# Early release of the gain vectors from the parameter transposes, and a reordered first-chunk start-up on ScalarE and VectorE

A Trainium2 kernel in raw Bass, reviewed for correctness before it was run.

## The reference

~~~python
import jax, jax.numpy as jnp
from jax import lax
import numpy as np
D_MODEL = 1024
BATCH = 1
SEQ = 1024
DEPTH = 1
DEC_BATCH = 8
DEC_SEQ = 4
PAST_LEN = 8192
PAGE_SIZE = 128
D_MIX = D_MODEL
D_CONV = D_MIX // 2
D_LRU = D_MIX - D_CONV
CONV_GROUPS = 8
LRU_HEADS = 8
LRU_HEAD_DIM = D_LRU // LRU_HEADS
CONV_WIDTH = 31
LRU_CONV_WIDTH = 4
LRU_C = 8.0
D_FF = 2816
D_PLE = 256
D_IN = 2 * D_CONV + 2 * D_LRU
EPS = 1e-6
FFN_RES_WEIGHT = 0.5
kernel_name = "hymba_conformer_rglru_macaron_step"
def rmsnorm(x, g):
    xf = x.astype(jnp.float32)
    y = xf * lax.rsqrt(jnp.mean(xf * xf, axis=-1, keepdims=True) + EPS)
    return (y * g.astype(jnp.float32)).astype(x.dtype)
def swiglu_ffn(x, w_gu, w_down):
    gu = x @ w_gu
    gate, up = jnp.split(gu, 2, axis=-1)
    return (jax.nn.silu(gate) * up) @ w_down
def causal_dwconv(xp, w, b):
    c = xp.shape[-1]
    y = lax.conv_general_dilated(xp, w[:, None, :].astype(xp.dtype), window_strides=(1,),
                                 padding='VALID', dimension_numbers=('NWC', 'WIO', 'NWC'),
                                 feature_group_count=c)
    return y + b
def lru_combine(left, right):
    a_l, b_l = left
    a_r, b_r = right
    return a_l * a_r, a_r * b_l + b_r
def mixer_block(x, conv_buf, lconv_buf, h0, pre_g, post_g, w_in, conv_w, conv_b, conv_norm_g,
                lru_conv_w, lru_conv_b, lru_wa, lru_ba, lru_wx, lru_bx, lru_lambda, w_out):
    bsz, t, _ = x.shape
    h = rmsnorm(x, pre_g)
    u = h @ w_in
    u_val, u_glu, u_x, u_gelu = jnp.split(u, [D_CONV, 2 * D_CONV, 2 * D_CONV + D_LRU], axis=-1)
    g = u_val * jax.nn.sigmoid(u_glu)
    gp = jnp.concatenate([conv_buf.astype(g.dtype), g], axis=1)
    c = causal_dwconv(gp, conv_w, conv_b)
    c = jax.nn.silu(rmsnorm(c, conv_norm_g))
    new_conv_buf = gp[:, -(CONV_WIDTH - 1):, :]
    xp = jnp.concatenate([lconv_buf.astype(u_x.dtype), u_x], axis=1)
    xc = causal_dwconv(xp, lru_conv_w, lru_conv_b)
    new_lconv_buf = xp[:, -(LRU_CONV_WIDTH - 1):, :]
    xh = xc.reshape(bsz, t, LRU_HEADS, LRU_HEAD_DIM)
    r = jax.nn.sigmoid(jnp.einsum('bthi,hij->bthj', xh, lru_wa).reshape(bsz, t, D_LRU) + lru_ba)
    i_g = jax.nn.sigmoid(jnp.einsum('bthi,hij->bthj', xh, lru_wx).reshape(bsz, t, D_LRU) + lru_bx)
    log_a = -LRU_C * r.astype(jnp.float32) * jax.nn.softplus(-lru_lambda.astype(jnp.float32))
    a = jnp.exp(log_a)
    bterm = jnp.sqrt(-jnp.expm1(2.0 * log_a)) * (i_g * xc).astype(jnp.float32)
    bterm = bterm.at[:, 0, :].add(a[:, 0, :] * h0.astype(jnp.float32))
    _, hs = lax.associative_scan(lru_combine, (a, bterm), axis=1)
    h_last = hs[:, -1, :].astype(h0.dtype)
    yb = hs.astype(x.dtype) * jax.nn.gelu(u_gelu)
    out = jnp.concatenate([c, yb], axis=-1) @ w_out
    return x + rmsnorm(out, post_g), new_conv_buf, new_lconv_buf, h_last
def decoder_layer(x, p, conv_buf, lconv_buf, h0, l,
                  ffn1_pre_g, ffn1_post_g, ffn1_w_gu, ffn1_w_down,
                  mix_pre_g, mix_post_g, w_in, conv_w, conv_b, conv_norm_g,
                  lru_conv_w, lru_conv_b, lru_wa, lru_ba, lru_wx, lru_bx, lru_lambda, w_out,
                  ffn2_pre_g, ffn2_post_g, ffn2_w_gu, ffn2_w_down,
                  ple_norm_g, ple_w_gate, ple_w_proj, ple_post_g):
    x = x + FFN_RES_WEIGHT * rmsnorm(swiglu_ffn(rmsnorm(x, ffn1_pre_g[l]), ffn1_w_gu[l], ffn1_w_down[l]),
                                     ffn1_post_g[l])
    x, cb, lcb, hl = mixer_block(x, conv_buf, lconv_buf, h0, mix_pre_g[l], mix_post_g[l], w_in[l],
                                 conv_w[l], conv_b[l], conv_norm_g[l], lru_conv_w[l], lru_conv_b[l],
                                 lru_wa[l], lru_ba[l], lru_wx[l], lru_bx[l], lru_lambda[l], w_out[l])
    x = x + FFN_RES_WEIGHT * rmsnorm(swiglu_ffn(rmsnorm(x, ffn2_pre_g[l]), ffn2_w_gu[l], ffn2_w_down[l]),
                                     ffn2_post_g[l])
    gate = jax.nn.sigmoid(rmsnorm(x, ple_norm_g[l]) @ ple_w_gate[l])
    e = p @ ple_w_proj[l]
    x = x + rmsnorm(gate * e, ple_post_g[l])
    return x, cb, lcb, hl
def setup_inputs(seed: int = 0) -> dict:
    key = jax.random.key(seed)
    ks = iter(jax.random.split(key, 40))
    f32 = jnp.float32
    def nrm(shape, scale):
        return jax.random.normal(next(ks), shape, f32) * scale
    def gain(shape):
        return 1.0 + 0.05 * jax.random.normal(next(ks), shape, f32)
    x_prompt = nrm((BATCH, SEQ, D_MODEL), 1.0)
    x_sample = nrm((DEC_BATCH, DEC_SEQ, D_MODEL), 1.0)
    cache_conv = nrm((DEPTH, DEC_BATCH, CONV_WIDTH - 1, D_CONV), 0.5)
    state_lru_conv = nrm((DEPTH, DEC_BATCH, LRU_CONV_WIDTH - 1, D_LRU), 0.5)
    state_lru_h = nrm((DEPTH, DEC_BATCH, D_LRU), 0.5)
    p_prompt = nrm((DEPTH, BATCH, SEQ, D_PLE), 1.0)
    p_sample = nrm((DEPTH, DEC_BATCH, DEC_SEQ, D_PLE), 1.0)
    u = jax.random.uniform(next(ks), (DEPTH, D_LRU), f32, minval=0.9, maxval=0.999)
    a0 = u ** (1.0 / LRU_C)
    lru_lambda = jnp.log(a0) - jnp.log1p(-a0)
    return {
        "x_prompt": x_prompt, "x_sample": x_sample,
        "cache_conv": cache_conv, "state_lru_conv": state_lru_conv, "state_lru_h": state_lru_h,
        "p_prompt": p_prompt, "p_sample": p_sample,
        "ffn1_pre_g": gain((DEPTH, D_MODEL)), "ffn1_post_g": gain((DEPTH, D_MODEL)),
        "ffn1_w_gu": nrm((DEPTH, D_MODEL, 2 * D_FF), D_MODEL ** -0.5),
        "ffn1_w_down": nrm((DEPTH, D_FF, D_MODEL), D_FF ** -0.5),
        "mix_pre_g": gain((DEPTH, D_MODEL)), "mix_post_g": gain((DEPTH, D_MODEL)),
        "w_in": nrm((DEPTH, D_MODEL, D_IN), D_MODEL ** -0.5),
        "conv_w": nrm((DEPTH, CONV_WIDTH, D_CONV), CONV_WIDTH ** -0.5),
        "conv_b": nrm((DEPTH, D_CONV), 0.01),
        "conv_norm_g": gain((DEPTH, D_CONV)),
        "lru_conv_w": nrm((DEPTH, LRU_CONV_WIDTH, D_LRU), LRU_CONV_WIDTH ** -0.5),
        "lru_conv_b": nrm((DEPTH, D_LRU), 0.01),
        "lru_wa": nrm((DEPTH, LRU_HEADS, LRU_HEAD_DIM, LRU_HEAD_DIM), LRU_HEAD_DIM ** -0.5),
        "lru_ba": nrm((DEPTH, D_LRU), 0.01),
        "lru_wx": nrm((DEPTH, LRU_HEADS, LRU_HEAD_DIM, LRU_HEAD_DIM), LRU_HEAD_DIM ** -0.5),
        "lru_bx": nrm((DEPTH, D_LRU), 0.01),
        "lru_lambda": lru_lambda,
        "w_out": nrm((DEPTH, D_MIX, D_MODEL), D_MIX ** -0.5),
        "ffn2_pre_g": gain((DEPTH, D_MODEL)), "ffn2_post_g": gain((DEPTH, D_MODEL)),
        "ffn2_w_gu": nrm((DEPTH, D_MODEL, 2 * D_FF), D_MODEL ** -0.5),
        "ffn2_w_down": nrm((DEPTH, D_FF, D_MODEL), D_FF ** -0.5),
        "ple_norm_g": gain((DEPTH, D_MODEL)),
        "ple_w_gate": nrm((DEPTH, D_MODEL, D_MODEL), D_MODEL ** -0.5),
        "ple_w_proj": nrm((DEPTH, D_PLE, D_MODEL), D_PLE ** -0.5),
        "ple_post_g": gain((DEPTH, D_MODEL)),
    }
def reference(x_prompt, x_sample, cache_conv, state_lru_conv, state_lru_h, p_prompt, p_sample,
              ffn1_pre_g, ffn1_post_g, ffn1_w_gu, ffn1_w_down,
              mix_pre_g, mix_post_g, w_in, conv_w, conv_b, conv_norm_g,
              lru_conv_w, lru_conv_b, lru_wa, lru_ba, lru_wx, lru_bx, lru_lambda, w_out,
              ffn2_pre_g, ffn2_post_g, ffn2_w_gu, ffn2_w_down,
              ple_norm_g, ple_w_gate, ple_w_proj, ple_post_g):
    dt = x_prompt.dtype
    xp, xs = x_prompt, x_sample
    conv_p, lconv_p, h_p = [], [], []
    conv_s, lconv_s, h_s = [], [], []
    for l in range(DEPTH):
        zc = jnp.zeros((BATCH, CONV_WIDTH - 1, D_CONV), dt)
        zl = jnp.zeros((BATCH, LRU_CONV_WIDTH - 1, D_LRU), dt)
        zh = jnp.zeros((BATCH, D_LRU), state_lru_h.dtype)
        xp, cb, lcb, hl = decoder_layer(
            xp, p_prompt[l], zc, zl, zh, l,
            ffn1_pre_g, ffn1_post_g, ffn1_w_gu, ffn1_w_down,
            mix_pre_g, mix_post_g, w_in, conv_w, conv_b, conv_norm_g,
            lru_conv_w, lru_conv_b, lru_wa, lru_ba, lru_wx, lru_bx, lru_lambda, w_out,
            ffn2_pre_g, ffn2_post_g, ffn2_w_gu, ffn2_w_down,
            ple_norm_g, ple_w_gate, ple_w_proj, ple_post_g)
        conv_p.append(cb); lconv_p.append(lcb); h_p.append(hl)
        xs, cb, lcb, hl = decoder_layer(
            xs, p_sample[l], cache_conv[l], state_lru_conv[l], state_lru_h[l], l,
            ffn1_pre_g, ffn1_post_g, ffn1_w_gu, ffn1_w_down,
            mix_pre_g, mix_post_g, w_in, conv_w, conv_b, conv_norm_g,
            lru_conv_w, lru_conv_b, lru_wa, lru_ba, lru_wx, lru_bx, lru_lambda, w_out,
            ffn2_pre_g, ffn2_post_g, ffn2_w_gu, ffn2_w_down,
            ple_norm_g, ple_w_gate, ple_w_proj, ple_post_g)
        conv_s.append(cb); lconv_s.append(lcb); h_s.append(hl)
    new_conv_p = jnp.stack(conv_p)
    new_lru_conv_p = jnp.stack(lconv_p)
    new_lru_h_p = jnp.stack(h_p)
    new_conv_s = jnp.stack(conv_s)
    new_lru_conv_s = jnp.stack(lconv_s)
    new_lru_h_s = jnp.stack(h_s)
    return (xp, xs, new_conv_p, new_lru_conv_p, new_lru_h_p, new_conv_s, new_lru_conv_s, new_lru_h_s)
_drawn_inputs = setup_inputs
def setup_inputs(seed=0):
    import zlib
    import numpy as np
    out = dict(_drawn_inputs(seed))
    spreads = {}
    factors = {'conv_b': 5.181,
     'lru_ba': 21.346,
     'lru_bx': 8.0,
     'ffn2_pre_g': 2.842,
     'ffn2_post_g': 4.067,
     'ple_norm_g': 19.666,
     'ple_post_g': 2.958}
    for name, (base, spread) in spreads.items():
        noise = np.random.default_rng([zlib.crc32(name.encode()), seed]).standard_normal(out[name].shape)
        drawn = base * np.exp(spread * noise) if base else spread * noise
        out[name] = __import__('jax').numpy.asarray(drawn.astype(out[name].dtype))
    for name, factor in factors.items():
        out[name] = (out[name] * factor).astype(out[name].dtype)
    return out
~~~

## The kernel before

This version passed the check below.

Parts that the change does not touch are left out, as marked.

~~~python
from contextlib import ExitStack
import concourse.bass as bass
from concourse import mybir
F32 = mybir.dt.float32
F32R = mybir.dt.float32r
ALU = mybir.AluOpType
ACT = mybir.ActivationFunctionType
P = 128
D = 1024
KT = D // P
FF = 2816
NJ = 4
PLE = 256
PT = PLE // P
SEQ, NB, DEC = 1024, 8, 4
TOK = SEQ + NB * DEC
NC = 3
C = TOK // NC
LAST = SEQ - 2 * C
CW, LW = 31, 4
CH, LH = CW - 1, LW - 1
BLK = 32
NBLK = 2 * NB + 1 + SEQ // BLK
NOUT = NBLK - 1
CG = 8
CSLOT = BLK // CG
EPS = 1e-6
LINE = 64
A_LINES = ((2, 2), (2, 2), (2, 2))
WD_LINES = (0, 0)
G = 2
NI = FF // P // G
WIDE = 256
HALF = KT * WIDE // 2
PAIRS = KT // 2
SQ = 3
BANKS = 6
STEP = NC * (2 * G + KT)
VECTORS = [("ffn1_pre_g", 8), ("ffn1_post_g", 8), ("mix_pre_g", 8), ("mix_post_g", 8),
# ... lines 40 to 42 left out
ROW = {}
for _name, _n in VECTORS:
    ROW[_name] = sum(n for _, n in VECTORS[:len(ROW)])
NROWS = sum(n for _, n in VECTORS)
OUT_UNITS = ((0, 1, 2, 3), (2, 3, 4, 5), (4, 5, 6, 7))
def out_tiles(c):
    return [2 * (n % 4) + t for n in OUT_UNITS[c] for t in range(2)]
PLE_SEQ = [(c, n) for c in range(NC) for n in OUT_UNITS[c]]
def ring_plan():
# ... lines 52 to 62 left out
    put_x(0, range(4))
    put("params")
    put_x(0, range(4, KT))
    for c in range(NC):
# ... lines 67 to 118 left out
NORMS = ([("pre1", c, KT) for c in range(NC)]
# ... lines 120 to 124 left out
NORM = {(n, c): i for i, (n, c, _) in enumerate(NORMS)}
TILES = [t for _, _, t in NORMS]
BEHIND = [i for i, (n, _, _) in enumerate(NORMS) if not n.startswith("pre")]
SEAM, SEAM_POST = NORM["pre2", 1], NORM["post1", 2]
# ... lines 129 to 138 left out
SQ_AT = {im: n for n, im in enumerate(square_order())}
ADD_AT = {im: n for n, im in enumerate(im for im in square_order() if im[1])}
CHAIN = list(range(len(NORMS)))
CHAIN[NORM["pre3", 0]], CHAIN[NORM["post2", 1]] = NORM["post2", 1], NORM["pre3", 0]
CHAIN[SEAM], CHAIN[SEAM_POST] = SEAM_POST, SEAM
POS = {i: n for n, i in enumerate(CHAIN)}
UNIT_SLOTS = {(2, 4): 0, (2, 5): 1, **{(3, n): 2 + n for n in range(6)}}
PAIR_SLOTS = ((None, None), (8, 9), (None, 10), (11, 12), (None, 13), (14, 15))
# ... lines 147 to 181 left out
RING, RING_N = ring_plan()
AUX = aux_plan()
WIDE0 = {"ffn1": 0, "mix": 2 * NI, "ffn2": 2 * NI + 16, "ple": 4 * NI + 16}
N_WIDE = WIDE0["ple"] + 8
# ... lines 186 to 193 left out
EARLY = 5
AHEAD = 5
# ... lines 196 to 211 left out
def build(nc, a, out):
    ctx = ExitStack()
    with ctx:
# ... lines 215 to 241 left out
        sq, sq_at, _ = place("sq", [P, SQ, C])
        ident_r = tile("ident", [P, P], F32R)
        ident = ident_r[:, :].bitcast(F32)
        ones = tile("ones", [P, 2])
        params = tile("params", [P, 3 * P])
        half_g = tile("half_g", [P, 2 * KT])
        eps_t = tile("eps_t", [P, 1])
# ... lines 249 to 263 left out
        x_in8 = place("x_in8", [P, 1, D], offset=wd_at + 4096)[0]
        rows = place("rows", [P, 3 * P], offset=wd_at)[0]
        st_rows = place("st_rows", [P, NJ * P], offset=wd_at + 4 * 3 * P)[0]
        p_in, _, e = place("p_in", [P, 3 * NC, PLE], offset=tmp_at)
# ... lines 268 to 315 left out
        toep_dram = nc.dram_tensor("toeplitz", (NJ * P, 2, BLK, BLK), F32, kind="Internal").ap()
        ps = ctx.enter_context(nc.psum_tensor("ps", [P, BANKS, 512], F32))
        ps_aux = ctx.enter_context(nc.psum_tensor("ps_aux", [P, 2, 512], F32))
# ... lines 319 to 347 left out
        def vec(name, k):
            return params[:, ROW[name] + k:ROW[name] + k + 1]
        def gt(j):
            return (gt_even, gt_odd, gt_even, gt_last)[j]
# ... lines 352 to 355 left out
        def st_in(j, r0, r1):
            return params[:, 2 * P + 32 * j + r0:2 * P + 32 * j + r1]
        def sem(name):
            return ctx.enter_context(nc.semaphore(name))
# ... lines 360 to 395 left out
        cache_in = [sem(f"cache_in{b}") for b in range(2)]
        toep_in = [sem(f"toep_in{b}") for b in range(2)]
        gt_done = sem("gt_done")
        conv_back = sem("conv_back")
        gate_in = sem("gate_in")
        gate_zero = sem("gate_zero")
        vg_half = sem("vg_half")
        gsrc_zero = sem("gsrc_zero")
        gw_hi_done = sem("gw_hi_done")
        gw_lo_done = sem("gw_lo_done")
        xc_done = sem("xc_done")
        xc_hi_done = sem("xc_hi_done")
        xc_lo_done = sem("xc_lo_done")
        lru_act = sem("lru_act")
        lru_gain = sem("lru_gain")
        lru_sqrt = sem("lru_sqrt")
        scan_done = sem("scan_done")
        gelu_done = sem("gelu_done")
        yb_done = sem("yb_done")
        yb_hi_done = sem("yb_hi_done")
        yb_lo_done = sem("yb_lo_done")
        cn_done = sem("cn_done")
        cn_silu = sem("cn_silu")
        yc_lo_done = sem("yc_lo_done")
        conv_out = [sem(f"conv_out{j}") for j in range(NJ)]
        states_out = sem("states_out")
        p_read = sem("p_read")
        pt_hi = sem("pt_hi")
        gate_sig = sem("gate_sig")
        y_fin = sem("y_fin")
        y_gain = sem("y_gain")
        last_rows = sem("last_rows")
        y_out = [sem(f"y_out{c}") for c in range(NC)]
        block = ctx.enter_context(nc.Block())
        gu_src = [a[f"ffn{f}_w_gu"][0].rearrange("(k p) (s i n) -> s i p k n", p=P, s=2, n=WIDE)
                  for f in (1, 2)]
        down_src = [a[f"ffn{f}_w_down"][0].rearrange("(i t p) n -> i p t n", t=G, p=P)
                    for f in (1, 2)]
        win_src = a["w_in"][0].rearrange("(k p) (u n) -> u p k n", p=P, n=WIDE)
        wout_src = a["w_out"][0].rearrange("(k p) (u n) -> u p k n", p=P, n=WIDE)
        pg_src = a["ple_w_gate"][0].rearrange("(k p) (u n) -> u p k n", p=P, n=WIDE)
        IN_UNITS = [0, 2, 1, 3, 4, 5, 6, 7]
        def wide_src(v):
            if v < WIDE0["mix"]:
                return gu_src[0][v % 2, v // 2]
            if v < WIDE0["mix"] + 8:
                return win_src[IN_UNITS[v - WIDE0["mix"]]]
            if v < WIDE0["ffn2"]:
                return wout_src[(v - WIDE0["mix"]) % 4]
            if v < WIDE0["ple"]:
                v -= WIDE0["ffn2"]
                return gu_src[1][v % 2, v // 2]
            return pg_src[(v - WIDE0["ple"]) % 4]
        def wide_gain(v):
            if v < WIDE0["mix"]:
                return "ffn1_pre_g"
            if v < WIDE0["mix"] + 8:
                return "mix_pre_g"
            if v < WIDE0["ffn2"]:
                return None
            return "ffn2_pre_g" if v < WIDE0["ple"] else "ple_norm_g"
        def wide_last_use(v):
            if v < WIDE0["mix"] or WIDE0["ffn2"] <= v < WIDE0["ple"]:
                f = int(v >= WIDE0["ffn2"])
                v -= WIDE0["ffn2"] if f else 0
# ... lines 461 to 482 left out
        def load_rows(eng, half):
            for name, n in VECTORS[8 * half:8 * half + 8]:
                src = a[name] if name != "lru_conv_w" else a[name][0]
                eng.dma_start(rows[ROW[name]:ROW[name] + n, 0:P],
                              src.rearrange("a (k p) -> (a k) p", p=P)).then_inc(rows_in, 16)
            if half == 0:
                return
            eng.dma_start(rows[0:CW * NJ, P:2 * P],
                          a["conv_w"][0].rearrange("a (k p) -> (a k) p", p=P)).then_inc(rows_in, 16)
            eng.dma_start(st_rows[0:NB * LH, :],
                          a["state_lru_conv"][0].rearrange("b w n -> (b w) n")).then_inc(rows_in, 16)
            eng.dma_start(st_rows[NB * LH:NB * LH + NB, :], a["state_lru_h"][0]).then_inc(rows_in, 16)
        FIRST = NORM["conv", 0]
        GATED = 2 * FIRST
        LAST_GATED = AUX["i", 11] + 1 - GATED
# ... lines 498 to 619 left out
        def _(eng):
            eng.memset(ident[:, :], 0.0).then_inc(const_ready, 1)
            eng.memset(ones[:, 0:1], 1.0 / (P * KT)).then_inc(const_ready, 1)
            eng.memset(ones[:, 1:2], 1.0 / (P * NJ)).then_inc(const_ready, 1)
            eng.memset(eps_t[:, :], EPS).then_inc(const_ready, 1)
            eng.memset(std[:, 12:15], -0.5).then_inc(const_ready, 1)
            eng.wait_ge(const_ready, 5)
            eng.affine_select(out=ident_r[:, :], in_=ident[:, :], compare_op=ALU.not_equal, fill=1.0,
                              base=0, pattern=[[-1, P]], channel_multiplier=1
                              ).then_inc(const_ready, 1)
# ... lines 630 to 690 left out
        def _(eng):
            def bank(n, ncols=C):
                if n >= BANKS:
                    eng.wait_ge(psum_free, n - BANKS + 1)
                return ps[:, n % BANKS, 0:ncols]
            def bank_at(base_n, off):
                eng.wait_ge(psum_free, base_n + (off - BANKS + 1))
            def passes(dst, wh, wl, xh, xl, first, last):
                eng.matmul(dst, wl, xh, start=first, stop=False)
# ... lines 700 to 745 left out
            def norm_spread(name, c):
# ... lines 747 to 753 left out
                for q in range(3):
                    t0 = min(P * q, C - P)
                    mm = eng.transpose(ps_aux[:, n % 2, t0:t0 + P],
                                       inverse(i)[:, q:q + 1].broadcast_to([P, P]), ident[:, :])
                mm.then_inc(aux_full, 1)
            def down_products(f, i, c, ms=range(KT), mid=None):
                Q = NI * NC * G * f
                eng.wait_ge(a_lo_done, i * (NC * G) + (Q + 2 * c + 2))
                for m in ms:
                    off = down_tile(f, i, c, m)
                    bank_at(i * STEP, off)
                    dst = ps[:, off % BANKS, 0:C]
                    for t in range(G):
                        sl = slice(t * D + m * P, t * D + m * P + P)
# ... lines 768 to 772 left out
            def last_downs(f, mid):
                i, c = NI - 1, NC - 1
                done = i * (NC * G) + NI * NC * G * f + 2 * c
                def half(m, t):
# ... lines 777 to 779 left out
                    sl = slice(t * D + m * P, t * D + m * P + P)
                    mm = passes(ps[:, off % BANKS, 0:C], wd_hi[:, sl], wd_lo[:, sl],
                                a_hi(c, t), a_lo(c, t), t == 0, t == G - 1)
                    if t == G - 1:
# ... lines 784 to 793 left out
            SPECS = [(0, 0), (0, 1), (1, 0), (1, 1)]
            def gate_products(f, i, c, mid=None, ts=range(4)):
                for t in ts:
# ... lines 797 to 801 left out
                    bank_at(i * STEP, off)
                    tile_product(ps[:, off % BANKS, 0:C], s, h, c, mid and (lambda k: mid(c, t, k)),
                                 halves=2 * (WIDE0["ffn2"] + s) if by_half else None)
            def wide_ready(f, i, s):
# ... lines 806 to 833 left out
                def in_downs(m):
                    if m == 0:
                        norm_spread(pre, 0)
                    if m == 3:
                        norm_sum(post, 1)
                    if m == 6:
                        norm_spread(post, 1)
                gate_products(f, i, 0)
                gate_products(f, i, 1, ts=(0,))
                down_ready(f, i)
                down_products(f, i, 0)
                gate_products(f, i, 1, in_gates, (1, 2, 3))
                gate_products(f, i, 2, ts=(0,))
                down_products(f, i, 1)
                gate_products(f, i, 2, in_gates, (1, 2, 3))
                last_downs(f, in_downs)
            def to_features(src, n, c, k):
                dst = bank(n)
                for q in range(3):
                    w = min(P, C - P * q)
                    mm = eng.transpose(dst[:, P * q:P * q + w],
                                       src(3 * c + q)[0:w, k * P:k * P + P], ident[0:w, 0:w])
                mm.then_inc(psum_full, 1)
            def features(c, ks):
                if c < NC:
                    eng.wait_ge(x_read[c], 48 + 16 * (c == 2))
                    for k in ks:
                        to_features(piece, RING["xT", c, k], c, k)
            eng.wait_ge(const_ready, 6)
            features(0, range(4))
            eng.wait_ge(rows_in, 16 * (len(VECTORS) + 3))
            dst = bank(RING["params"], 512)
            eng.transpose(dst[:, 0:NROWS], rows[0:NROWS, 0:P], ident[0:NROWS, 0:NROWS])
            eng.transpose(dst[:, P:P + CW * NJ], rows[0:CW * NJ, P:2 * P],
                          ident[0:CW * NJ, 0:CW * NJ])
            for j in range(NJ):
                mm = eng.transpose(dst[:, 2 * P + 32 * j:2 * P + 32 * j + 32],
                                   st_rows[0:32, j * P:j * P + P], ident[0:32, 0:32])
            mm.then_inc(psum_full, 1)
            features(0, range(4, KT))
            for c in range(NC):
                def first_sums(k):
                    if k == 4:
                        norm_sum("pre1", c)
                    if k == 6:
                        norm_spread("pre1", c)
                def third(k):
                    if k in (2, 5):
                        features(c + 1, (4 + k // 4,))
                def fourth(k):
                    if k in (2, 5):
                        features(c + 1, (6 + k // 4,))
                start_products(c, (0, 1), first_sums)
                features(c + 1, range(4))
                start_products(c, (2,), third)
                start_products(c, (3,), fourth)
            down_ready(0, 0)
            for c in range(NC):
                down_products(0, 0, c)
            with eng.Fori(1, NI - 1) as i:
                ffn_step(0, i)
            ffn_last(0, "post1", "pre2")
            def vg_group(c, ns, mid=None):
                dsts = [bank(RING["vg", c, n]) for n in ns]
                for k in range(KT):
# ... lines 899 to 913 left out
            def vg_part(c, ns, q):
                eng.wait_ge(x_lo_done, PAIRS * c + q + 1)
                for n in ns:
                    at = RING["vg", c, n]
                    dst = bank(at) if q == 0 else ps[:, at % BANKS, 0:C]
                    for k in (2 * q, 2 * q + 1):
                        wh, wl = wide(n // 2, k, n % 2)
# ... lines 921 to 1031 left out
            n = RING["state"]
            eng.wait_ge(psum_free, n - BANKS + 1)
            for j in range(NJ):
                mm = eng.transpose(ps[0:36, n % BANKS, j * P:j * P + P], st_out[:, j, :], ident[:, :])
            mm.then_inc(psum_full, 1)
            def out_unit(c, n):
# ... lines 1038 to 1109 left out
            def to_tokens(c, hs=range(6)):
                for h in hs:
                    t0, dst = tokens(c, h), bank(RING["y", c, h], 512)
                    for k in range(4):
# ... lines 1114 to 1116 left out
                        else:
                            eng.wait_ge(y_gain, KT * (c - 1) + out_tiles(c).index(kk) + 1)
                        mm = eng.transpose(dst[:, k * P:k * P + P], acc[:, kk, t0:t0 + P], ident[:, :])
                    mm.then_inc(psum_full, 1)
            def x_to_tokens(c, hs):
# ... lines 1122 to 1173 left out
        def _(eng):
            own = [0]
            def done(ins):
                own[0] += 1
                ins.then_inc(act_own, 1)
                eng.wait_ge(act_own, own[0])
            def split_half(v, h, s=None, gain=None, last_use=None, waited=False):
                if s is None:
                    s, gain = v % 2, wide_gain(v)
# ... lines 1183 to 1195 left out
            def split_wide(v):
                for h in range(2):
                    split_half(v, h)
            def split_down(d, last_use=None):
                if last_use is not None:
# ... lines 1201 to 1241 left out
            def silu(f, i, c, h):
                R, Q = RING["ffn", f], NI * NC * G * f
# ... lines 1244 to 1248 left out
            def hidden_hi(f, i, c, h):
                R, Q = RING["ffn", f], NI * NC * G * f
# ... lines 1251 to 1272 left out
            def halves(f, i):
                def next_half(s, h):
                    V = WIDE0[f"ffn{f + 1}"]
                    if isinstance(i, int) and i == NI - 1:
                        split_half(V + 2 * NI + s, h)
                    else:
                        split_half(i * 2 + (V + 2 + s), h, s, f"ffn{f + 1}_pre_g",
                                   i * STEP + (gate_tile(f, i, 2, 1 + 2 * s) + 1))
                return next_half
# ... lines 1282 to 1294 left out
            def ffn_last(f, post, pre, x0):
# ... lines 1296 to 1316 left out
                silu(f, i, 2, 0)
                pair(0, 2)
                half(0, 0)
                pair(0, 3)
                for m in range(3):
                    post_square(f, post, 1, m)
                silu(f, i, 2, 1)
                hidden_hi(f, i, 2, 0)
                mean(pre, 0)
                post_square(f, post, 1, 3)
                post_square(f, post, 1, 4)
                hidden_hi(f, i, 2, 1)
                for m in range(5, KT):
                    post_square(f, post, 1, m)
                half(0, 1)
                spread(pre, 0)
                mean(post, 1)
                spread(post, 1)
                half(1, 0)
                pair(1, 0)
                half(1, 1)
            def feature(c, ks):
                for k in ks:
                    n = RING["xT", c, k]
                    eng.wait_ge(psum_full, n + 1)
                    eng.activation(x_hi[:, k, cols(c)], ps[:, n % BANKS, 0:C], ACT.Copy)
                    square(NORM["pre1", c], k, ps[:, n % BANKS, 0:C])
            load_x(eng, 0)
            load_rows(eng, 0)
            eng.wait_ge(const_ready, 6)
            eng.activation(std[:, 7:8], ones[:, 0:1], ACT.Silu)
            feature(0, range(4))
            eng.wait_ge(psum_free, RING["params"] + 1)
            split_half(0, 0)
            split_half(0, 1)
            feature(0, range(4, KT))
            split_half(1, 0)
            for c in range(NC):
                mean("pre1", c)
                if c == 0:
                    split_half(1, 1)
                spread("pre1", c)
                if c < 2:
                    feature(c + 1, range(4))
                    hidden_chunk(0, 0, c, None,
                                 lambda at: at == "u0" and feature(c + 1, range(4, KT)))
                else:
                    hidden_chunk(0, 0, c, halves(0, 0), lambda at: at == "g0" and down_hi_part(0, 0))
            eng.wait_ge(half_done, 1)
            eng.activation(sp[:, 1, :], sp[:, 0, :], ACT.Exp).then_inc(sp_act, 1)
            for h in range(2):
                halves(0, 0)(1, h)
            eng.wait_ge(rev_done, 2)
            for j in range(NJ):
                for half in range(2):
                    first = rev[:, j, 2 * BLK * half + BLK - 1:2 * BLK * half + BLK]
                    rows_of = bass.AP(tensor=first.tensor, offset=first.offset,
                                      ap=[first.ap[0], [-1, BLK], [1, BLK]])
                    eng.dma_start(toep_dram[P * j:P * j + P, half, :, :], rows_of
                                  ).then_inc(taps_out, 16)
            with eng.Fori(1, NI - 1) as i:
                ffn_step(0, i)
            ffn_last(0, "post1", "pre2", 0)
            def p_features(c):
                for k in range(PT):
                    n = RING["pT", c, k]
                    eng.wait_ge(psum_full, n + 1)
                    eng.activation(a_hi(c, k), ps[:, n % BANKS, 0:C], ACT.Copy
                                   ).then_inc(pt_hi, 1)
            def sigmoid_glu(n, ring_n):
# ... lines 1387 to 1410 left out
            eng.wait_ge(vg_half, 1)
            split_half(WIDE0["mix"] + 2, 0, waited=True)
            pair_hi(2, 0, acc_tile, 3)
            pre2_square(5)
# ... lines 1415 to 1417 left out
            eng.wait_ge(psum_full, wide_last_use(WIDE0["mix"]))
            split_half(WIDE0["mix"] + 2, 1, waited=True)
            mean("pre2", 2)
            spread("pre2", 2)
# ... lines 1422 to 1478 left out
            for p in range(1, 6):
# ... lines 1480 to 1483 left out
                if p == 4:
                    split_half(WIDE0["mix"] + 6, 0)
                if first is not None:
                    conv_evict(first)
# ... lines 1488 to 1491 left out
                if p == 4:
                    split_half(WIDE0["mix"] + 6, 1)
                if second is not None:
                    conv_evict(second)
# ... lines 1496 to 1559 left out
            def oc_copy(c, m):
# ... lines 1561 to 1565 left out
                if (c, m) == (0, 4):
                    eng.wait_ge(yc_lo_done, NJ * NC)
                eng.activation(oc_tile(c, m)[:, 0, :], ps[:, n % BANKS, 0:C], ACT.Copy
                               ).then_inc(psum_free, 1)
            def out_square(c, at):
# ... lines 1571 to 1603 left out
            for at, m in enumerate(out_tiles(2)):
# ... lines 1605 to 1618 left out
                if at == 5:
                    split_wide(WIDE0["ffn2"])
            split_half(WIDE0["ffn2"] + 1, 0)
            pre3_pair(1, 2)
            split_half(WIDE0["ffn2"] + 1, 1)
            pre3_pair(1, 3)
            for b in range(KT):
# ... lines 1626 to 1628 left out
            def first_down(c, m):
# ... lines 1630 to 1633 left out
                eng.wait_ge(psum_full, n + 1)
                eng.activation(acc_tile(c, m)[:, 0, :], ps[:, n % BANKS, 0:C], ACT.Copy
                               ).then_inc(psum_free, 1)
            def hook(c, at):
# ... lines 1638 to 1681 left out
            def to_rows(what, c, hs):
                for h in hs:
# ... lines 1684 to 1687 left out
                    eng.wait_ge(psum_free, n)
                    eng.activation(y_piece(c, h), ps[:, n % BANKS, :], ACT.Copy).then_inc(psum_free, 1)
            def gained(c, ms=range(KT)):
                for b in ms:
# ... lines 1692 to 1756 left out
        def _(eng):
            own = [0]
            def mark(ins):
                own[0] += 1
                ins.then_inc(dve_own, 1)
                return own[0]
            def done(ins):
                mark(ins)
                eng.wait_ge(dve_own, own[0])
            def bank(n):
                eng.wait_ge(psum_full, n + 1)
                return ps[:, n % BANKS, 0:C]
            def bank_at(reg, n):
                eng.wait_ge(psum_full, reg + (n + 1))
                return ps[:, n % BANKS, 0:C]
            def split_tile(v, k, s=None, gain=None):
                if s is None:
# ... lines 1774 to 1786 left out
                if k % 4 == 3:
                    ins.then_inc(wide_lo, 1)
            def split_half(v, h):
                for k in range(4 * h, 4 * h + 4):
                    split_tile(v, k)
            def split_wide(v):
                for h in range(2):
                    split_half(v, h)
            def split_down(d):
                eng.wait_ge(down_hi, d + 1)
# ... lines 1797 to 1827 left out
            def apply_pair(post, c, x0, src, gain, pre, q, mid=None, lows=None):
# ... lines 1829 to 1831 left out
                before = pre and q - 1 in lows and q > 0
                n = mark(eng.tensor_tensor(two, two, r.unsqueeze(1).broadcast_to([P, 2, C]),
                                           ALU.mult))
                if before:
                    pair_x_lo(c, x0, src, q - 1)
                eng.wait_ge(dve_own, n)
                for h in range(2):
                    t = src(c, m + h)[:, 0, :]
                    n = mark(eng.scalar_tensor_tensor(t, t, gain(m + h),
                                                      f32(x_hi[:, m + h, cols(c)]),
                                                      ALU.mult, ALU.add))
# ... lines 1843 to 1853 left out
            def scaled(f, i, c, h, up):
                R, Q = RING["ffn", f], NI * NC * G * f
# ... lines 1856 to 1861 left out
            def hidden(f, i, c, h):
                R, Q = RING["ffn", f], NI * NC * G * f
# ... lines 1864 to 1898 left out
            def tiles(f, i):
                def next_tile(s, k):
                    V = WIDE0[f"ffn{f + 1}"]
# ... lines 1902 to 1935 left out
            def ffn_last(f, post, pre, x0):
# ... lines 1937 to 1941 left out
                def close(c):
                    hidden(f, i, c, 0)
                    hidden(f, i, c, 1)
                def low(c):
                    hidden_lo(f, i, c, 0)
                    hidden_lo(f, i, c, 1)
# ... lines 1948 to 1954 left out
                close(0)
                low(0)
                take(1, 0)
                for m in range(KT):
# ... lines 1959 to 1965 left out
                pair(0, 1, last_up, ())
                low(1)
                pair_low(pre, 0, x0, acc_tile, 0)
                take(2, 0)
# ... lines 1970 to 1986 left out
                add_square(NORM[post, 1], 3)
                hidden(f, i, 2, 1)
                add_square(NORM[post, 1], 4)
                hidden_lo(f, i, 2, 1)
                add_square(NORM[post, 1], 5)
                down(f, i, 2, 0)
                add_square(NORM[post, 1], 6)
                down(f, i, 2, 1)
                add_square(NORM[post, 1], 7)
                for k in range(KT):
                    tiles(f, i)(0, k)
                for m in (2, 3, 4):
                    down(f, i, 2, m)
                pair(1, 0)
                down(f, i, 2, 5)
                for k in range(4):
                    tiles(f, i)(1, k)
                down(f, i, 2, 6)
                down(f, i, 2, 7)
                if f == 1:
                    return
                pair_low(pre, 1, x0, acc_tile, 0)
                for k in range(4, KT):
                    tiles(f, i)(1, k)
                    add_square(NORM[post, 2], k - 3)
            def p_features(c):
                for k in range(PT):
                    n = RING["pT", c, k]
                    eng.wait_ge(pt_hi, PT * c + k + 1)
                    eng.tensor_tensor(a_lo(c, k), ps[:, n % BANKS, 0:C],
                                      f32(a_hi(c, k)), ALU.subtract
                                      ).then_inc(psum_free, 1)
            def vectors():
                eng.wait_ge(psum_full, RING["params"] + 1)
                src = ps[:, RING["params"] % BANKS, :]
                width = 2 * P
                n = mark(eng.tensor_copy(params[:, 0:NROWS], src[:, 0:NROWS]))
                n = mark(eng.tensor_copy(params[:, P:P + CW * NJ], src[:, P:P + CW * NJ]))
                eng.tensor_copy(params[:, width:3 * P], src[:, width:3 * P]).then_inc(psum_free, 1)
                eng.wait_ge(dve_own, n)
            def constants():
                lam = params[:, ROW["lru_lambda"]:ROW["lru_lambda"] + NJ]
                done(eng.tensor_scalar(sp[:, 2, :], lam, -1.0, None, ALU.mult))
                eng.tensor_tensor(sp[:, 0, :], sp[:, 2, :], lam, ALU.min).then_inc(half_done, 1)
                for f in range(2):
                    g0 = ROW[f"ffn{f + 1}_post_g"]
                    done(eng.tensor_scalar(half_g[:, KT * f:KT * f + KT], params[:, g0:g0 + KT], 0.5,
                                           None, ALU.mult))
            def reverse_taps():
                done(eng.memset(rev[:, :, :], 0.0))
                taps = params[:, P:P + CW * NJ].rearrange("p (t j) -> p j t", j=NJ)
                eng.tensor_copy(rev[:, :, BLK - 1:BLK - 1 + CW], taps[:, :, ::-1]
                                ).then_inc(rev_done, 1)
                eng.tensor_copy(rev[:, :, 2 * BLK:2 * BLK + CW - 1], taps[:, :, CW - 2::-1]
                                ).then_inc(rev_done, 1)
            def softplus():
                eng.wait_ge(sp_act, 1)
                done(eng.tensor_scalar(sp[:, 3, :], sp[:, 1, :], 2.0, None, ALU.add))
                done(eng.reciprocal(sp[:, 4, :], sp[:, 3, :]))
                done(eng.tensor_tensor(sp[:, 3, :], sp[:, 1, :], sp[:, 4, :], ALU.mult))
                done(eng.tensor_tensor(sp[:, 4, :], sp[:, 3, :], sp[:, 3, :], ALU.mult))
                done(eng.tensor_scalar(sp[:, 5, :], sp[:, 4, :], 1.0 / 17, 1.0 / 15, ALU.mult, ALU.add))
                for d in (13, 11, 9, 7, 5, 3, 1):
                    done(eng.tensor_tensor(sp[:, 5, :], sp[:, 5, :], sp[:, 4, :], ALU.mult))
                    done(eng.tensor_scalar(sp[:, 5, :], sp[:, 5, :], 1.0 / d, None, ALU.add))
                done(eng.tensor_tensor(sp[:, 5, :], sp[:, 5, :], sp[:, 3, :], ALU.mult))
                done(eng.tensor_scalar(sp[:, 2, :], sp[:, 2, :], 0.0, None, ALU.max))
                done(eng.scalar_tensor_tensor(sp[:, 5, :], sp[:, 5, :], 2.0, sp[:, 2, :], ALU.mult,
                                              ALU.add))
                done(eng.tensor_scalar(sp[:, 6, :], sp[:, 5, :], -8.0, None, ALU.mult))
                done(eng.tensor_scalar(sp[:, 7, :], sp[:, 5, :], 8.0, None, ALU.mult))
            def low(c, k):
                n = RING["xT", c, k]
                eng.wait_ge(sq_done, SQ_AT[NORM["pre1", c], k] + 1)
                eng.tensor_tensor(x_lo[:, k, cols(c)], ps[:, n % BANKS, 0:C],
                                  f32(x_hi[:, k, cols(c)]), ALU.subtract
                                  ).then_inc(psum_free, 1)
            def low_and_sum(c, ks):
                for k in ks:
                    low(c, k)
                    if k:
                        add_square(NORM["pre1", c], k)
            def behind_gates(c, at):
                if at == "g1":
                    low_and_sum(c, range(6))
                if at == "u0":
                    low_and_sum(c, (6, 7))
            for k in range(4):
                low(0, k)
            vectors()
            add_square(0, 1)
            split_half(0, 0)
            split_half(0, 1)
            for k in range(4, KT):
                low(0, k)
                add_square(0, k - 2)
            add_square(0, 6)
            add_square(0, 7)
            split_half(1, 0)
            split_half(1, 1)
            for c in range(2):
                hidden_chunk(0, 0, c, None, lambda at: behind_gates(c + 1, at))
            hidden_chunk(0, 0, 2, tiles(0, 0), lambda at: at == "g0" and split_down(0))
            constants()
            down_sums(0, 0)
            softplus()
            reverse_taps()
            with eng.Fori(1, NI - 1) as i:
                ffn_step(0, i)
            ffn_last(0, "post1", "pre2", 0)
            glu_n = [0]
            def parts(c):
                return C if c < 2 else LAST
            def new_tokens(j):
                return gsrc[j % 2][:, SEQ:].rearrange("p (b t) -> p b t", b=NB)[:, :, 0:DEC]
            def put_g(c, j, src, r, op_in1=None):
                w = parts(c)
                ins = eng.tensor_tensor(gsrc[j % 2][:, C * c:C * c + w], src[:, 0:w],
                                        r[:, 0:w], ALU.mult)
                if c == 2:
                    ins = eng.tensor_tensor(
                        new_tokens(j),
                        src[:, w:C].rearrange("p (b t) -> p b t", b=NB),
                        r[:, w:C].rearrange("p (b t) -> p b t", b=NB), ALU.mult)
                ins.then_inc(psum_free, 1)
            def value(n, c, j):
                put_g(c, j, bank(n), rstd("pre2", c))
            def glu_gate(n, c, j):
# ... lines 2115 to 2171 left out
            add_square(NORM["pre2", 2], 7)
            split_half(WIDE0["mix"] + 2, 1)
            glu_mults(1)
            eng.wait_ge(gsrc_zero, 2)
# ... lines 2176 to 2218 left out
            def lru_front(x):
# ... lines 2220 to 2223 left out
                if c == 0:
                    mark(eng.memset(ux_p[:, t, 0:LH], 0.0))
                    mark(eng.tensor_copy(
                        ux_s[:, t, :, 0:LH],
                        st_in(j, 0, NB * LH).rearrange("p (b w) -> p b w", b=NB)))
# ... lines 2229 to 2242 left out
                for tap in range(LW):
                    wt = params[:, ROW["lru_conv_w"] + tap * NJ + j:][:, 0:1]
                    pieces = [(xc[:, b, 0:w], ux_p[:, t, tap:tap + w])]
                    if c == 2:
# ... lines 2247 to 2250 left out
                    for dst, s_ in pieces:
# ... lines 2252 to 2256 left out
                        if tap < LW - 1:
                            mark(ins)
                ins.then_inc(xc_done, 1)
                if c == 2:
# ... lines 2261 to 2282 left out
            def lru_scan(x):
# ... lines 2284 to 2292 left out
                if c == 2:
                    mark(ins)
                    for b in range(NB):
                        o = LAST + DEC * b
# ... lines 2297 to 2312 left out
            for p in range(1, 6):
# ... lines 2314 to 2321 left out
                if p == 4:
                    split_half(WIDE0["mix"] + 6, 0)
                lru_scale(p - 1)
                lru_low(p)
                lru_scan(2 * p - 2)
                lru_scan(2 * p - 1)
                if p == 4:
                    split_half(WIDE0["mix"] + 6, 1)
            def gelu_in(n):
                j, c, t = lru_tile(n)
# ... lines 2332 to 2410 left out
            eng.wait_ge(psum_full, k + 1)
            eng.tensor_copy(st_stage[0:36, :], ps[0:36, k % BANKS, :]).then_inc(psum_free, 1)
            conv_scale(1)
            split_wide(WIDE0["mix"] + 10)
# ... lines 2415 to 2495 left out
            def finish_rows(c):
                i = NORM["post4", c]
                eng.wait_ge(root_done, POS[i] + 1)
                for h in range(6):
# ... lines 2500 to 2502 left out
                    r = inverse(i)[:, h % 3:h % 3 + 1]
                    eng.scalar_tensor_tensor(y, ps[:, n % BANKS, :], r, y, ALU.mult, ALU.add
                                             ).then_inc(last_rows if c == 2 else psum_free, 1)
            def post3_pair(c, q, lows=None):
                apply_pair("post3", c, 6 * PAIRS, acc_tile, half_gain(1), "pre4", q, lows=lows)
            gates(0, (0,))
            split_half(WIDE0["ple"] + 1, 1)
            p_features(0)
            gates(0, (1,))
# ... lines 2512 to 2567 left out
_INS = ["x_prompt", "x_sample", "cache_conv", "state_lru_conv", "state_lru_h", "p_prompt",
# ... lines 2569 to 2573 left out
_OUTS = [("y_prompt", (1, SEQ, D)), ("y_sample", (NB, DEC, D)), ("conv_p", (1, 1, CH, NJ * P)),
# ... lines 2575 to 2577 left out
def kernel(**inputs):
# ... lines 2579 to 2583 left out
    for name in _INS:
        arr = _np.ascontiguousarray(inputs[name])
        arrays[f"in_{name}_dram"] = arr
        ins[name] = nc.dram_tensor(f"in_{name}_dram", arr.shape, mybir.dt.from_np(arr.dtype),
                                   kind="ExternalInput").ap()
    for i, (name, shape) in enumerate(_OUTS):
        outs[name] = nc.dram_tensor(f"out_{i}_dram", shape, F32, kind="ExternalOutput").ap()
# ... lines 2591 to 2594 left out
~~~

## The change

The change shortens the start-up before the first products. The first weight tile needs only the gain rows, so the transpose that produces them now signals `gains_full`. VectorE copies those columns into `params` at once and signals `gains_out`, so ScalarE can begin `split_half(0, 0)` without waiting for the transposes and copies of the convolution taps and the state rows. The remaining features, squares, low parts and weight halves of chunk 0 are interleaved so that ScalarE and VectorE stay busy together.

~~~diff
--- before.py
+++ after.py
@@ -424,8 +424,10 @@
         gate_sig = sem("gate_sig")
         y_fin = sem("y_fin")
         y_gain = sem("y_gain")
         last_rows = sem("last_rows")
+        gains_full = sem("gains_full")
+        gains_out = sem("gains_out")
         y_out = [sem(f"y_out{c}") for c in range(NC)]
         block = ctx.enter_context(nc.Block())
         gu_src = [a[f"ffn{f}_w_gu"][0].rearrange("(k p) (s i n) -> s i p k n", p=P, s=2, n=WIDE)
                   for f in (1, 2)]
@@ -862,9 +864,10 @@
             eng.wait_ge(const_ready, 6)
             features(0, range(4))
             eng.wait_ge(rows_in, 16 * (len(VECTORS) + 3))
             dst = bank(RING["params"], 512)
-            eng.transpose(dst[:, 0:NROWS], rows[0:NROWS, 0:P], ident[0:NROWS, 0:NROWS])
+            eng.transpose(dst[:, 0:NROWS], rows[0:NROWS, 0:P], ident[0:NROWS, 0:NROWS]
+                          ).then_inc(gains_full, 1)
             eng.transpose(dst[:, P:P + CW * NJ], rows[0:CW * NJ, P:2 * P],
                           ident[0:CW * NJ, 0:CW * NJ])
             for j in range(NJ):
                 mm = eng.transpose(dst[:, 2 * P + 32 * j:2 * P + 32 * j + 32],
@@ -1345,12 +1348,14 @@
             load_rows(eng, 0)
             eng.wait_ge(const_ready, 6)
             eng.activation(std[:, 7:8], ones[:, 0:1], ACT.Silu)
             feature(0, range(4))
+            eng.wait_ge(gains_out, 1)
+            split_half(0, 0)
+            feature(0, (4, 5))
+            split_half(0, 1)
+            feature(0, (6, 7))
             eng.wait_ge(psum_free, RING["params"] + 1)
-            split_half(0, 0)
-            split_half(0, 1)
-            feature(0, range(4, KT))
             split_half(1, 0)
             for c in range(NC):
                 mean("pre1", c)
                 if c == 0:
@@ -2015,13 +2020,17 @@
                     eng.wait_ge(pt_hi, PT * c + k + 1)
                     eng.tensor_tensor(a_lo(c, k), ps[:, n % BANKS, 0:C],
                                       f32(a_hi(c, k)), ALU.subtract
                                       ).then_inc(psum_free, 1)
+            def gains():
+                eng.wait_ge(gains_full, 1)
+                eng.tensor_copy(params[:, 0:NROWS], ps[:, RING["params"] % BANKS, 0:NROWS]
+                                ).then_inc(gains_out, 1)
             def vectors():
                 eng.wait_ge(psum_full, RING["params"] + 1)
                 src = ps[:, RING["params"] % BANKS, :]
                 width = 2 * P
-                n = mark(eng.tensor_copy(params[:, 0:NROWS], src[:, 0:NROWS]))
+                eng.wait_ge(gains_out, 1)
                 n = mark(eng.tensor_copy(params[:, P:P + CW * NJ], src[:, P:P + CW * NJ]))
                 eng.tensor_copy(params[:, width:3 * P], src[:, width:3 * P]).then_inc(psum_free, 1)
                 eng.wait_ge(dve_own, n)
             def constants():
@@ -2070,17 +2079,24 @@
                 if at == "g1":
                     low_and_sum(c, range(6))
                 if at == "u0":
                     low_and_sum(c, (6, 7))
-            for k in range(4):
+            for k in range(3):
                 low(0, k)
+            gains()
+            low(0, 3)
             vectors()
             add_square(0, 1)
             split_half(0, 0)
+            low(0, 4)
+            add_square(0, 2)
+            add_square(0, 3)
+            low(0, 5)
+            add_square(0, 4)
             split_half(0, 1)
-            for k in range(4, KT):
-                low(0, k)
-                add_square(0, k - 2)
+            low(0, 6)
+            add_square(0, 5)
+            low(0, 7)
             add_square(0, 6)
             add_square(0, 7)
             split_half(1, 0)
             split_half(1, 1)
~~~

## The check

The check is the build for the chip, then a run in the instruction-level simulator with its race detector on. The run must end, and the outputs must be finite and agree with the reference within bounds. The ways it can end:

A. it passes
B. a data race: two accesses to the same memory (SBUF, PSUM or DRAM) that nothing orders, a PSUM bank conflict among them
C. a semaphore race: a wait that different increments can meet, or an increment or clear that is not ordered with a wait and can change what the wait sees
D. deadlock or hang: instructions wait on each other for ever, whether the build finds the cycle, the simulator stops, or the run times out
E. NaN or inf turns up in an output or on the way
F. wrong values: finite, but they differ from the reference by more than the check allows
G. a read of memory that was never written or still holds another tile's data, or an access out of bounds
H. the build refuses the kernel: no space, an operand or instruction that the hardware rules do not allow, or a check of the builder such as low-precision accumulation
I. the chip stops the program with an error

## The review, before the run

**PSUM bank of the parameters (highest risk).** The ring puts four `xT` tiles first and then `params`, so `RING["params"]` is 4 and the bank is 4. `dst = bank(RING["params"], 512)` is one whole 2 KiB bank.

TensorE writes it six times:
- the gain rows go to columns 0:NROWS;
- the taps go to columns 128:252;
- four state blocks go to columns 256:384.

Before the change, the only release was `mm.then_inc(psum_full, 1)` on the last of the six. VectorE read the bank only after `eng.wait_ge(psum_full, RING["params"] + 1)`.

Now the first transpose carries `.then_inc(gains_full, 1)`. VectorE waits only for that before `eng.tensor_copy(params[:, 0:NROWS], ps[:, RING["params"] % BANKS, 0:NROWS])`. TensorE has no wait between its first transpose and the other five. Nothing therefore orders the VectorE read of bank 4 against five TensorE writes into bank 4, on the same partitions.

The columns are disjoint and the values read are complete, so byte by byte there is no conflict. The Trainium skill's PSUM page gives the rule per bank and 32-partition quadrant. A TensorE write and a VectorE read there at one time collide even at disjoint columns, and the hardware does not arbitrate.

The overlap is also likely in time. TensorE first waits for all 18 row DMAs, `16 * (len(VECTORS) + 3)`. By then `low(0, 0..2)` may well be finished, leaving VectorE parked on `gains_full`. The copy then starts while the tap and state transposes run.

Elsewhere in the visible code a ring bank is released once, after its last write: `to_features`, `to_tokens`, the state rows, and `norm_spread` on the auxiliary bank. `low` also waits for `sq_done`, so ScalarE has left the bank before VectorE reads it. This is the one visible place that breaks that habit.

**`gains_full`, `gains_out`.** Each has one increment, outside any loop. The waits are for 1, on VectorE, and on ScalarE and VectorE respectively. Safe.

**`params` visibility.** ScalarE reads gain columns after `gains_out`. VectorE waits for `gains_out` in `vectors()` and for `dve_own` after the tap copy, before `split_half(0, 0)` uses a gain. The later writes to `params` go to other columns. Safe.

**`dve_own`.** There is one mark fewer, but targets come from `own[0]`, so they shift together.

**`psum_free`.** `low` 0 to 3 gives 4 and `vectors()` gives 5, then `low` 4 to 7 gives 9. The order is the same as before, and `gains()` does not touch it. ScalarE's wait for 5 now stands before `split_half(1, 0)` and is met. TensorE's `xT` tiles at ring places 6, 7 and 8 need 1, 2 and 3. Safe.

**Square slots (SQ = 3).** The old order let squares 0 to 3 finish with no add, so square k should need add k − 3.
- Square 4 needs add 1, issued before `split_half(0, 0)`.
- Square 5 needs add 2, issued after `low(0, 4)`.
- Square 6 needs add 3, and square 7 needs add 4. Both come before VectorE's `split_half(0, 1)`.

No cycle appears. Adds 2 and 3 now run back to back, as adds 6 and 7 already did.

**Weight halves.** ScalarE still produces (0,0), (0,1), (1,0), (1,1), and VectorE consumes them in that order. VectorE's `split_half(0, 1)` waits on ScalarE, which first finishes square 5. That needs only add 2, already issued. Safe.

**TensorE start.** `norm_sum("pre1", 0)` needs add 7, which precedes VectorE's `split_half(1, 0)`. No cycle.

**Shapes, numerics, uninitialised reads.** The columns and arithmetic are the same, and columns 0:NROWS are fully written before `gains_full`. Two more semaphores are unlikely to exhaust the 256 on the core, of which some are reserved.

**Least trust:** the copy in `gains()` while bank 4 is still being written. If the detector compared only bytes, the version would pass. A bank-level check stops it.

A 14%, B 78%, C 2%, D 2%, E 0.5%, F 1%, G 1%, H 1%, I 0.5%.

Forecast: B.

## The result

The version failed with a data race.

~~~text
PsumBankConflict: PSUM bank conflict (core 0): DVE READ(ps) and the earlier PE WRITE(ps) both use PSUM bank 4, partitions 0-31, and nothing orders them: the earlier instruction is PE instruction #14 and engine DVE is only synchronized with PE instructions through #13. Two engines may not access one 2048-byte PSUM bank within the same 32-partition quadrant at the same time, reads included and whether or not their bytes overlap (here partitions 0-127 on PE and 0-127 on DVE): the bank is one single-ported RAM per partition and the hardware does not arbitrate. On trn2 the NEFF runs to completion and NRT reports TRAINIUM_NC_ERROR_TYPE_PSUM_COLLISION (NRT_EXEC_COMPLETED_WITH_ERR, code 1004), a colliding read can return corrupted data and a colliding Activation or DVE write is mostly dropped; measured for every pairing of a PE write, an Activation read or write and a DVE read or write in one block, clean across quadrants and across banks. Order the two with a semaphore wait, or put them on different banks. (neuron-cc's scheduler fences such pairs, in a pass concourse does not run; Tile serializes the accesses to each PSUM bank.)
Prior Instruction I-743 :  PE Matmult out=[dt.float32@ps_set+2176:[[3072, 128], [1, 124]]] in=[dt.float32@ident_61_set:[[128, 124], [1, 124]], dt.float32@rows_89_set+128:[[384, 124], [1, 128]]] start_tensor_calc=True stop_tensor_calc=True is_transpose=True tile_size=(128, 128) tile_position=(0, 0) 
Current Instruction I-9607 : DVE TensorCopy wait:S[gains_full]>=1 out=[dt.float32@params_63_set:[[384, 128], [1, 104]]] in=[dt.float32@ps_set+2048:[[3072, 128], [1, 104]]]  update:S[gains_out]++1
~~~

## The repair

A later version passed the same check. Against the failing version:

~~~diff
--- before.py
+++ after.py
@@ -859,19 +859,19 @@
             def features(c, ks):
                 if c < NC:
                     eng.wait_ge(x_read[c], 48 + 16 * (c == 2))
                     for k in ks:
                         to_features(piece, RING["xT", c, k], c, k)
             eng.wait_ge(const_ready, 6)
             features(0, range(4))
             eng.wait_ge(rows_in, 16 * (len(VECTORS) + 3))
             dst = bank(RING["params"], 512)
-            eng.transpose(dst[:, 0:NROWS], rows[0:NROWS, 0:P], ident[0:NROWS, 0:NROWS]
+            eng.transpose(ps_aux[:, 1, 0:NROWS], rows[0:NROWS, 0:P], ident[0:NROWS, 0:NROWS]
                           ).then_inc(gains_full, 1)
             eng.transpose(dst[:, P:P + CW * NJ], rows[0:CW * NJ, P:2 * P],
                           ident[0:CW * NJ, 0:CW * NJ])
             for j in range(NJ):
                 mm = eng.transpose(dst[:, 2 * P + 32 * j:2 * P + 32 * j + 32],
                                    st_rows[0:32, j * P:j * P + P], ident[0:32, 0:32])
             mm.then_inc(psum_full, 1)
             features(0, range(4, KT))
             for c in range(NC):
@@ -2017,19 +2017,19 @@
             def p_features(c):
                 for k in range(PT):
                     n = RING["pT", c, k]
                     eng.wait_ge(pt_hi, PT * c + k + 1)
                     eng.tensor_tensor(a_lo(c, k), ps[:, n % BANKS, 0:C],
                                       f32(a_hi(c, k)), ALU.subtract
                                       ).then_inc(psum_free, 1)
             def gains():
                 eng.wait_ge(gains_full, 1)
-                eng.tensor_copy(params[:, 0:NROWS], ps[:, RING["params"] % BANKS, 0:NROWS]
+                eng.tensor_copy(params[:, 0:NROWS], ps_aux[:, 1, 0:NROWS]
                                 ).then_inc(gains_out, 1)
             def vectors():
                 eng.wait_ge(psum_full, RING["params"] + 1)
                 src = ps[:, RING["params"] % BANKS, :]
                 width = 2 * P
                 eng.wait_ge(gains_out, 1)
                 n = mark(eng.tensor_copy(params[:, P:P + CW * NJ], src[:, P:P + CW * NJ]))
                 eng.tensor_copy(params[:, width:3 * P], src[:, width:3 * P]).then_inc(psum_free, 1)
                 eng.wait_ge(dve_own, n)
~~~

## Which parts matter

Each of these was run through the same check:

- only the part of the repair at lines 868 to 868 (from `eng.transpose(dst[:, 0:NROWS], rows[0:NROWS, 0:P], ident[0:NROWS, 0:NR`) of the failing version: failed with a data race, as before
- only the part of the repair at lines 2026 to 2026 (from `eng.tensor_copy(params[:, 0:NROWS], ps[:, RING["params"] % BANKS, 0:NR`) of the failing version: read memory that it had not written, or went out of bounds ("RuntimeError: Attempt to read data for psum tensor ps_aux (id: 2) accessed memory that's uninitialized")

## Why

The fault comes from two changed places taken together. On TensorE, the first of six transposes into one PSUM bank now signals by itself: `eng.transpose(dst[:, 0:NROWS], rows[0:NROWS, 0:P], ident[0:NROWS, 0:NROWS]` followed by `).then_inc(gains_full, 1)`. On VectorE, `gains()` waits only for that signal, `eng.wait_ge(gains_full, 1)`, and then reads `ps[:, RING["params"] % BANKS, 0:NROWS]`.

TensorE does not stop after its first transpose. With no wait in between, it issues the tap transpose into `dst[:, P:P + CW * NJ]` and four state transposes into columns 256 to 383 of the same `dst`. Only the last of these signals `psum_full`, for which `gains()` does not wait.

The tool's addresses identify the pair. One partition of `ps` holds 6 × 512 = 3072 elements, which is the step in both patterns. The read starts at 2048 = 4 × 512, so it is bank 4 from column 0, with 104 columns (`NROWS`). The write starts at 2176 = 2048 + 128, so it is bank 4 from column 128, with 124 = `CW * NJ` columns. That is the tap transpose. The bytes are disjoint, but the bank and the quadrants are the same.

The instruction numbers agree. `features(0, range(4))` issues 4 tiles of 3 transposes, which is 12. The gain transpose is then the 13th and the tap transpose the 14th, if the count starts at 1 and leaves out waits. VectorE is "only synchronized with PE instructions through #13", which is exactly what `gains_full` gives it.

In the earlier version the first VectorE read of this bank came after `eng.wait_ge(psum_full, RING["params"] + 1)`. That wait covers all six transposes.

The repair moves the gains to another bank. Line 868 makes TensorE write them to `ps_aux[:, 1, 0:NROWS]`, and line 2026 makes VectorE read them there. `ps_aux` is a separate PSUM tensor with 512 float32 per index, so index 1 is a whole 2 KiB bank. TensorE's five remaining transposes go on into bank 4 of `ps` while VectorE reads another bank. The write and the read of the new bank are ordered by `gains_full`. This cures the fault, because the gain copy no longer reads the bank that those five transposes write.

The runs of parts show that both lines are needed. With line 868 alone, VectorE still reads bank 4 with nothing to order it against the tap writes there, and the race remains. With line 2026 alone, VectorE reads `ps_aux`, which nothing has written, and the run stops with "accessed memory that's uninitialized".

The repair leaves the new order of `feature`, `low`, `add_square` and `split_half`, and the `gains_out` handshake, as they were. They passed with it, so they are not part of the fault.

The report names only the tap transpose. By the code the four state transposes are just as unordered against the copy, but no message shows it. The detector reports missing order, so the output does not settle whether the two accesses overlapped in time. The lines that order later auxiliary-bank writes behind the new VectorE read are not all visible; the passing run is the evidence for them.

## On a chip

Yes, whenever the copy and the later transposes overlap in time: the Trainium skill's PSUM page reports that a TensorE write and a VectorE read in one bank and quadrant raise `PSUM_COLLISION` even at disjoint columns, that the run ends with status 1004, and that colliding reads mostly return wrong data. Here the wrong data would land in the first `NROWS` columns of `params`, which hold the gains and other vectors such as `lru_lambda`. Whether the two would overlap on a given run is not shown.

## The review in hindsight

The forecast was right, and the cause is the one the review ranked first. The deciding step was to list all six TensorE writes into the one bank and then ask what stands between them: "TensorE has no wait between its first transpose and the other five."

The review then applied the rule at the right grain. It granted that "The columns are disjoint and the values read are complete", and still counted the pair as a conflict because the PSUM rule holds per bank and quadrant. It also worked out the bank correctly: ring place 4, hence bank 4, as in the tool's message.

Its clearances of the semaphore counts, the square slots and the order of the weight halves agree with the later run, in which those lines passed unchanged. No real flaw shows. Its remark that overlap in time is likely was not needed for the verdict and is not confirmed by the output, since the detector objects to missing order alone.

## What to carry to other kernels

When a change releases part of a PSUM bank early, list every later write the producer still makes to that bank, not only the columns that are read. A semaphore on the first of several writes does not order the reader against the writes after it, and unordered accesses by two engines to disjoint columns in the same bank and quadrant still conflict. To hand over a part early, put it in another bank and move the write and the read together, since moving only one left the race or read unwritten memory; then check that every other access to the new bank is ordered with both.
